# A change to a kernel

A Trainium2 kernel in raw Bass. Each change is traced through the code before it is run; then its result is given, and at the end why.

## The inputs

From the reference program:

~~~python
D_MODEL = 1024
BATCH = 1
SEQ = 512
DEPTH = 1
GRID_W = 64
CTX_LEN = 256
EPS = 1e-6
ROPE_BASE = 10000.0
Q_BLOCK = 128
N_MOD = 6
S5_WIDTH = D_MODEL // 4
S5_GROUP = 16
S5_GROUPS = S5_WIDTH // S5_GROUP
S5_STATE = 64
S5_DT_MIN = 0.001
S5_DT_MAX = 0.1
DIFF_HEADS = 4
DIFF_HEAD_DIM = 64
DIFF_V_DIM = 2 * DIFF_HEAD_DIM
DIFF_QK_WIDTH = DIFF_HEADS * 2 * DIFF_HEAD_DIM
DIFF_WIDTH = DIFF_HEADS * DIFF_V_DIM
DIFF_SCALE = DIFF_HEAD_DIM ** -0.5
MLA_HEADS = 4
MLA_Q_RANK = D_MODEL // 4
MLA_KV_RANK = D_MODEL // 8
MLA_NOPE = 64
MLA_ROPE = 32
MLA_V = 64
MLA_WIDTH = MLA_HEADS * MLA_V
MLA_SCALE = (MLA_NOPE + MLA_ROPE) ** -0.5
MIX_WIDTH = S5_WIDTH + DIFF_WIDTH + MLA_WIDTH
IN_SIZES = (S5_WIDTH, DIFF_QK_WIDTH, DIFF_QK_WIDTH, DIFF_WIDTH, MLA_Q_RANK, MLA_KV_RANK, MLA_ROPE)
IN_WIDTH = sum(IN_SIZES)
MOE_GROUPS = 4
MOE_PER_GROUP = 8
MOE_EXPERTS = MOE_GROUPS * MOE_PER_GROUP
MOE_TOP_K = 2
MOE_HIDDEN = D_MODEL // 2
kernel_name = "hybrid_s5_diffattn_mla_hmoe_dit"
~~~

The reference program's inputs, by name, type and shape:

~~~text
x: float32 [1, 512, 1024]
c: float32 [1, 1024]
ctx: float32 [1, 256, 1024]
c_ctx: float32 [1024]
w_mod: float32 [1, 1024, 6144]
b_mod: float32 [1, 6144]
norm_mix_g: float32 [1, 1024]
norm_ffn_g: float32 [1, 1024]
w_in: float32 [1, 1024, 2208]
s5_a_re: float32 [1, 2, 16, 64]
s5_a_im: float32 [1, 2, 16, 64]
s5_log_step: float32 [1, 2, 16]
s5_b_re: float32 [1, 2, 16, 64, 16]
s5_b_im: float32 [1, 2, 16, 64, 16]
s5_c_re: float32 [1, 2, 16, 16, 64]
s5_c_im: float32 [1, 2, 16, 16, 64]
s5_d: float32 [1, 256]
s5_w_glu: float32 [1, 256, 256]
s5_b_glu: float32 [1, 256]
diff_lambda: float32 [1, 4, 64]
diff_subln_g: float32 [1, 128]
mla_q_norm_g: float32 [1, 256]
mla_w_uq: float32 [1, 256, 384]
mla_kv_norm_g: float32 [1, 128]
mla_w_ukv: float32 [1, 128, 512]
w_out: float32 [1, 1024, 1024]
moe_w_group: float32 [1, 1024, 4]
moe_b_group: float32 [1, 4]
moe_w_router: float32 [1, 1024, 32]
moe_b_router: float32 [1, 32]
moe_w1: float32 [1, 32, 1024, 512]
moe_w3: float32 [1, 32, 1024, 512]
moe_w2: float32 [1, 32, 512, 1024]
final_norm_g: float32 [1024]
~~~

## The kernel

This version passes the check below. Parts that the changes do not touch are left out, as marked.

~~~python
import math
from contextlib import ExitStack
import concourse.bass as bass
from concourse import mybir
F32 = mybir.dt.float32
I32 = mybir.dt.int32
ALU = mybir.AluOpType
ACT = mybir.ActivationFunctionType
AX = mybir.AxisListType
P = 128
D = 1024
KD = D // P
LAT, CTX = 512, 256
TOK = CTX + LAT
NT, NCT = TOK // P, CTX // P
NLT = LAT // P
# ... lines 17 to 19 left out
S5W, GRP, NG, NS = 256, 16, 16, 64
NPAIR = NG // 2
CH = 8
NCH = TOK // CH
NCC = CTX // CH
NCL = LAT // CH
NPOW = CH + 1
# ... lines 27 to 30 left out
QRANK, KVRANK = 256, 128
DSCALE = DHD ** -0.5
MSCALE = MQ ** -0.5
LAM_INIT = 0.8 - 0.6 * math.exp(-0.3 * 0)
NE, EPG, NGR = 32, 8, 4
TOPK = 2
NBLK = NE + (LAT * TOPK - NE) // P
# ... lines 38 to 42 left out
R_SD, R_BGLU, R_QN, R_KVN, R_SUB, R_ARE, R_AIM, NROW = 80, 82, 84, 86, 87, 88, 104, 120
M_SH, M_SC, M_G, F_SH, F_SC, F_G = range(6)
# ... lines 45 to 48 left out
    ins = [("in", Z_Q - S5W, S5W), ("in", Z_Q, 512), ("in", Z_K, 512), ("in", Z_V, 512), ("in", Z_M, Z_ALL - Z_M)]
    return mod(0) + ins + mod(1) + mod(2) + [("out", 0), ("out", 1)]
def build(nc, a, out):
    ctx = ExitStack()
    sems = {}
    def sem(name):
        if name not in sems:
            sems[name] = ctx.enter_context(nc.semaphore(name))
        return sems[name]
# ... lines 58 to 64 left out
        def settle(self):
            self.eng.wait_ge(self.sem, self.n)
    with ctx:
        def sb(name, shape, dt=F32):
            return ctx.enter_context(nc.sbuf_tensor(name, shape, dt))
        RING = 3
        W = sb("W", [P, RING, 4096])
        HTR = sb("HTR", [P, 6144])
        QKV = sb("QKV", [P, 8192])
        MP = sb("MP", [P, 7168])
        S5R = sb("S5R", [P, 9984])
        ZR = sb("ZR", [P, 1984])
        CST = sb("CST", [P, 3 * P])
        ident, ones, tri = CST[:, 0:P], CST[:, P:2 * P], CST[:, 2 * P:3 * P]
# ... lines 79 to 83 left out
        modc = sb("modc", [P, 48, 2])
        gmc = sb("gmc", [P, KD, 2])
        gfc = sb("gfc", [P, KD])
# ... lines 87 to 104 left out
        QR = sb("QR", [P, 2, 512])
        io_i = sb("io_i", [P, NBLK], I32)
# ... lines 107 to 117 stand in the diff
            return PS[:, 512 * b + off:512 * b + off + n]
        hT = HTR[:, :].rearrange("p (k t) -> p k t", k=KD)
# ... lines 120 to 134 left out
        UT = S5R[:, 0:1536].rearrange("p (h j c) -> p h j c", h=2, j=CH)
        UU = S5R[:, 1536:3072].rearrange("p (g c) -> p g c", g=NG)
        yacc = S5R[:, 3072:4096].rearrange("p (g c) -> p g c", g=NG)
        CL = S5R[:, 4096:6400].rearrange("p (r q k n) -> p r q k n", r=2, q=NPAIR, k=NPOW)
        PBT = S5R[:, 6400:8448].rearrange("p (r q s) -> p r q s", r=2, q=NPAIR)
        TPL = S5R[:, 6400:8448].rearrange("p (g m) -> p g m", g=NG)
# ... lines 141 to 149 left out
        HH = MP[:, X0 + 3072:X0 + 3072 + 2 * NPAIR * (NCH + 1)].rearrange("p (r q c) -> p r q c", r=2, q=NPAIR)
# ... lines 151 to 159 left out
        GF = QKV[:, 4096:5120]
# ... lines 161 to 164 left out
        hg = S5R[:, 2048:3072]
        hgT = S5R[:, 3072:4096].rearrange("p (k s) -> p k s", k=KD)
# ... lines 167 to 173 stand in the diff
        mask = rt[:, 144:272].rearrange("p (t e) -> p t e", t=NLT)
        oneh = rt[:, 272:528].rearrange("p (k t e) -> p k t e", k=TOPK, t=NLT)
        emsk = rt[:, 528:656].rearrange("p (t e) -> p t e", t=NLT)
# ... lines 177 to 185 stand in the diff
        junk = rt[:, 2304:3328]
        junk2 = HTR[:, 4096:5120]
# ... lines 188 to 193 stand in the diff
        u_d = dram("u_d", [2 * P, CH, NCH])
        k_d = dram("k_d", [2, 2 * GRP, NPAIR, KW])
# ... lines 196 to 215 stand in the diff
        zi = {w: n for n, w in enumerate(ztiles)}
        turns = [w for w in ztiles if w[0] in ("q", "k", "m", "uq", "ukv")]
# ... lines 218 to 233 left out
        for g, b0 in ((1, 1), (2, 10)):
# ... lines 235 to 240 left out
        def used(n):
            what = plan[n]
            if what[0] == "out":
                return sem("op"), 2 * NLT
            if what[0] == "in":
                kind = "uqkvm"[[Z_Q - S5W, Z_Q, Z_K, Z_V, Z_M].index(what[1])]
                return sem("z"), max(i for w, i in zi.items() if w[0] == kind) + 1
            return sem("mod_used"), KD // 2 * what[1] + what[2] + 1
        block = ctx.enter_context(nc.Block())
        @block.sync
        def _(sp):
# ... lines 252 to 256 left out
            for n, what in enumerate(plan):
# ... lines 258 to 267 left out
                if what[0] == "mod":
                    _, g, r = what
                    src = a["w_mod"][0][2 * P * r:2 * P * (r + 1), 2048 * g:2048 * (g + 1)]
                    sp.dma_start(mslot(n), src.rearrange("(k p) n -> p k n", p=P)).then_inc(sem(f"ring_in{n % RING}"), 16)
# ... lines 272 to 275 left out
                    src = a["w_out"][0][:, 512 * what[1]:512 * (what[1] + 1)]
                sp.dma_start(wslot(n, src.shape[1]), src.rearrange("(k p) n -> p k n", p=P)).then_inc(
# ... lines 278 to 306 stand in the diff
                    sp.dma_start(yk_of[t][:, k, :], pair_d[k * LAT + t * P:k * LAT + (t + 1) * P, :]).then_inc(
                        sem(f"tile_in{t}"), 16)
            for t in range(NLT):
                sp.wait_ge(*((sem("fin"), t + 1) if t < 2 else (sem("fin_v"), t - 1)))
                sp.dma_start(out[0, t * P:(t + 1) * P, :], XN[:, t, :]).then_inc(sem("out_done"), 16)
            sp.wait_ge(sem("out_done"), 16 * NLT)
        @block.gpsimd
        def _(pool):
# ... lines 315 to 321 left out
                               pattern=[[-1, P]], channel_multiplier=1).then_inc(sem("ident"), 1)
# ... lines 323 to 339 left out
            st(pool.iota(io_i[:, :], pattern=[[1, NBLK]], base=0, channel_multiplier=0))
            for k in range(TOPK):
# ... lines 342 to 347 stand in the diff
            pool.memset(S5R[0:2 * GRP, 4096:4096 + 7 * NPAIR * GRP], 0.0).then_inc(sem("kz"), 1)
# ... lines 349 to 356 left out
            for r, name in enumerate(("s5_c_re", "s5_c_im")):
                for twice in range(2):
                    small(cn[:, 4 * r:4 * r + 4, NS * twice:NS * (twice + 1)],
# ... lines 360 to 365 stand in the diff
            small(wukv[:, :], a["mla_w_ukv"][0], "small_in")
# ... lines 367 to 371 left out
            for h in range(2):
                pool.dma_start(u_d[h * P:(h + 1) * P], UT[:, h]).then_inc(sem("u_out"), 16)
# ... lines 374 to 388 left out
            pool.wait_ge(sem("yacc"), 4)
            yv = y_d.rearrange("(g n) j c -> j n g c", n=GRP)
            for j in range(CH):
                pool.dma_start(yv[j], yacc[GRP * j:GRP * (j + 1)]).then_inc(sem("y_out"), 16)
# ... lines 393 to 398 stand in the diff
            pool.wait_ge(sem("xh_out"), 16 * NLT)
            pool.wait_ge(sem("xhf_tr"), NLT)
            pool.memset(hg, 0.0).then_inc(sem("hg_clear"), 1)
            pool.wait_ge(sem("slots_clear"), 16)
            for k in range(TOPK):
                pool.wait_ge(sem("pos_k"), k + 1)
                for t in range(NLT):
                    pool.indirect_dma_start(slot_d, bass.IndirectOffsetOnAxis(pos_k[:, k, t:t + 1], 0),
                                            pair_i[:, k, t, :], None, bounds_check=NBLK * P - 1,
                                            oob_is_err=False).then_inc(sem("slot_out"), 16)
            pool.wait_ge(sem("slot_out"), 16 * TOPK * NLT)
            pool.dma_start(slots[:, :, :], slot_d.rearrange("(r b) c -> r b c", r=P)).then_inc(sem("slot_in"), 16)
# ... lines 411 to 417 stand in the diff
                if not isinstance(count, int):
                    cell = cells.setdefault(sm.name, len(cells) + 1)
                    pool.tensor_tensor(held[:, cell:cell + 1], held[:, 0:1], held[:, 0:1], ALU.add)
            def entry(b, c):
                return slots[:, b:b + 1, c] if isinstance(b, int) else slots[:, bass.ds(b, 1), c]
            def gather(b):
                pool.tensor_copy(gidx[:, :], entry(b, 0)).then_inc(sem("gidx"), 1)
# ... lines 425 to 451 stand in the diff
                pool.wait_ge(sem("normed"), t + 1)
                pool.tensor_tensor(XN[:, t, :], XN[:, t, :], fng, ALU.mult).then_inc(sem("fin"), 1)
        @block.tensor
        def _(pe):
            mm, tr = pe.matmul, pe.transpose
            pe.wait_ge(sem("ident"), 1)
            pe.wait_ge(sem("c_in"), 32)
            tr(bank(1, R_BMOD), rows[0:R_BMOD, :], ident[0:R_BMOD, 0:R_BMOD]).then_inc(sem("c_t"), 1)
# ... lines 460 to 469 left out
                ins.then_inc(sem("mod_used"), 1)
# ... lines 471 to 478 left out
                    pe.wait_ge(sem("hT_a"), t - 2)
                    pe.wait_ge(sem("hT_d"), t - 2)
# ... lines 481 to 486 left out
            tr(bank(0, NROW), rows[0:NROW, :], ident[0:NROW, 0:NROW]).then_inc(sem("cols_t"), 1)
            pe.wait_ge(sem("lsb"), 1)
            tr(bank(7, 16), lsb[:, :, :].rearrange("p g s -> p (g s)"), ident[0:16, 0:16]).then_inc(sem("ls_t"), 1)
# ... lines 490 to 493 left out
            mod_rows(0, 3, 6)
# ... lines 495 to 502 stand in the diff
                    pe.wait_ge(sem("z_free"), n - 3)
# ... lines 504 to 512 stand in the diff
                ins.then_inc(sem("z"), 1)
# ... lines 514 to 517 left out
            pe.wait_ge(sem("bc"), 1)
# ... lines 519 to 558 left out
                    pe.wait_ge(sem("yacc"), 2)
# ... lines 560 to 593 left out
            def s5_outputs(d):
# ... lines 595 to 611 stand in the diff
            for t in range(NCT, NT):
# ... lines 613 to 635 left out
            pe.wait_ge(sem("yacc"), 4)
# ... lines 637 to 756 left out
            pe.wait_ge(sem("mask"), 1)
            for t in range(NLT):
# ... lines 759 to 831 stand in the diff
            def small(dst, src, name):
# ... lines 833 to 854 left out
                act.wait_ge(sem("mod_used"), KD // 2 * (g + 1))
# ... lines 856 to 878 left out
                ins.then_inc(sem("hT_a"), 1)
# ... lines 880 to 994 left out
            act.wait_ge(sem("gfc"), 1)
            for t in range(NLT):
                act.wait_ge(sem("xn"), 2 * t + 2)
                root_ms(XN[:, t, :], D, sml[:, 32 + t:33 + t], "xn_ms", junk2)
                if t >= 1:
                    for t2 in ([t - 1] if t < NLT - 1 else [t - 1, t]):
                        act.wait_ge(sem("xhf_tr"), t2 + 1)
                        for k in range(4):
                            ins = A(hfT[:, k, t2 * P:(t2 + 1) * P], bank(4 + 2 * (t2 % 2), P, k * P), ACT.Identity,
                                    scale=gfc[:, k:k + 1], bias=modc[:, 8 * F_SH + k, 0:1])
                        ins.then_inc(sem("hfT_a"), 1)
            act.wait_ge(sem("g_in"), 1)
            A(gra, gra, ACT.Exp).then_inc(sem("g_exp"), 1)
# ... lines 1008 to 1041 stand in the diff
            for t in range(NLT):
                act.wait_ge(sem("x_out"), t + 1)
# ... lines 1044 to 1047 left out
        def _(dve):
            V = nc.vector
            st = Chain(dve, "dve_steps")
            tt, ts, stt, cp = V.tensor_tensor, V.tensor_scalar, V.scalar_tensor_tensor, V.tensor_copy
            def bc(ap, n, axis):
                x = ap.unsqueeze(axis)
                shape = list(x.shape)
                shape[axis] = n
                return x.to_broadcast(shape)
# ... lines 1057 to 1127 left out
            dve.wait_ge(sem("modc"), 1)
# ... lines 1129 to 1133 left out
            for t in range(NT):
# ... lines 1135 to 1139 left out
                ins.then_inc(sem("hT_d"), 1)
            dve.wait_ge(sem("ct_t"), 1)
            ctv = PS[:, 3072:4096].rearrange("p (i q g n) -> p i q g n", i=8, q=4, g=2)
            for g2 in range(2):
                s = slice(NS * g2, NS * g2 + NS)
                for i in range(8):
                    r, d, hf = i // 4, i // 2 % 2, i % 2
                    ins = cp(BC[s, 2 + r, NPAIR * d + 4 * hf:NPAIR * d + 4 * hf + 4, :], ctv[s, i, :, g2, :])
# ... lines 1148 to 1157 stand in the diff
            def s5_setup(d, between=lambda i: None):
                q0 = NPAIR * d
# ... lines 1160 to 1234 left out
                    dve.wait_ge(sem("bc"), 1)
# ... lines 1236 to 1281 left out
                    dve.wait_ge(sem("yy"), 2 * d + h + 1)
# ... lines 1283 to 1285 left out
                        cp(dst, src).then_inc(sem("yacc"), 1)
                    else:
                        tt(dst, src, dst, ALU.add).then_inc(sem("yacc"), 1)
# ... lines 1289 to 1433 left out
                            ALU.mult).then_inc(sem("gfc"), 1)
# ... lines 1435 to 1470 left out
            dve.wait_ge(sem("gfc"), 1)
# ... lines 1472 to 1484 left out
            st(ts(tri_inc[0:NE, :], ident[0:NE, 0:NE], 1.0, None, ALU.mult))
# ... lines 1486 to 1491 stand in the diff
            st.settle()
# ... lines 1493 to 1522 left out
            first_max(oneh[:, 1], emsk, NE, wts[:, 6, :], ra)
# ... lines 1524 to 1535 stand in the diff
            st(ts(wts[:, 2, :], wts[:, 4, :], 1.0, None, ALU.add))
# ... lines 1537 to 1539 left out
            st(V.reciprocal(wts[:, 0, :], wts[:, 3, :]))
# ... lines 1541 to 1554 stand in the diff
                st(ts(blk, pos, -(P - 1) / 2.0, 1.0 / P, ALU.add, ALU.mult))
                st(ts(pos, pos, float(NBLK), None, ALU.mult))
                st.settle()
                st(ts(blk, blk, MAGIC, MAGIC, ALU.add, ALU.subtract))
# ... lines 1559 to 1598 stand in the diff
            for t in range(NLT):
                dve.wait_ge(sem(f"tile_in{t}"), 16 + 16 * TOPK)
# ... lines 1601 to 1603 left out
                stt(XN[:, t, :], y1, wts[:, 1, t:t + 1], XN[:, t, :], ALU.mult, ALU.add).then_inc(sem("x_out"), 1)
# ... lines 1605 to 1631 left out
~~~

## The check

Each version is built for the chip and then run in the instruction-level simulator with its race detector on. The run must end, and the outputs must be finite and agree with the reference within bounds. A version can fail by a data race, a semaphore race, a deadlock, NaN or inf, wrong values, a read of memory that it has not written, or a refusal by the build. The simulator fills memory that was never written with NaN and refuses most reads of bytes that still belong to an earlier tile.

## Change 1, to the kernel above

~~~diff
--- before.py
+++ after.py
@@ -107,11 +107,10 @@
         io_f = sb("io_f", [P, NBLK])
         pair_i = sb("pair_i", [P, TOPK, NLT, 2], I32)
         slots = sb("slots", [P, NBLK, 2], I32)
-        btab = sb("btab", [1, NBLK + 1], I32)
+        btab = sb("btab", [1, NBLK + 2], I32)
         pos_k = sb("pos_k", [P, TOPK, NLT], I32)
         gidx = sb("gidx", [P, 1], I32)
         sidx = sb("sidx", [P, 1], I32)
-        sidx_last = sb("sidx_last", [P, 1], I32)
         held = sb("held", [1, 8])
         PS = ctx.enter_context(nc.psum_tensor("PS", [P, 4096], F32))
         def bank(b, n=512, off=0):
@@ -167,7 +166,6 @@
         hid = S5R[:, 4096:4608]
         hidT = S5R[:, 4608:5120].rearrange("p (k s) -> p k s", k=4)
         ysb = S5R[:, 5120:6144]
-        ysb_last = S5R[:, 6656:7680]
         sg = S5R[:, 6144:6656]
         rt = S5R[:, 6656:9984]
         logit = rt[:, 0:144].rearrange("p (t e) -> p t e", t=NLT)
@@ -177,9 +175,13 @@
         ra = rt[:, 656:784].rearrange("p (t e) -> p t e", t=NLT)
         rb = rt[:, 784:912].rearrange("p (t e) -> p t e", t=NLT)
         tri_inc, tri128 = rt[:, 1000:1032], rt[:, 1032:1064]
-        nb_b, nbv, endv = rt[:, 1064:1192], rt[:, 1192:1193], rt[:, 1193:1194]
-        nbt = rt[:, 1194:1198]
-        cmpb = rt[:, 1200:1200 + NBLK + 1]
+        fb_b, hb_b = rt[:, 1064:1192], rt[:, 1320:1448]
+        fhv, endv = rt[:, 1192:1194], rt[:, 1194:1196]
+        nbt, left = rt[:, 1196:1200], rt[:, 1448:1449]
+        cmpf, cmph = rt[:, 1456:1456 + NBLK], rt[:, 1200:1200 + NBLK + 2]
+        triI128, rest128 = rt[:, 1504:1536], rt[:, 1536:1568]
+        tdb = rt[:, 1576:1640]
+        wexp, nful = rt[:, 1568:1569], rt[:, 1569:1570]
         goh = rt[:, 1260:1276].rearrange("p (t g) -> p t g", t=NLT)
         gra = rt[:, 1276:1292].rearrange("p (t g) -> p t g", t=NLT)
         gidxf = rt[:, 1292:1308].rearrange("p (t g) -> p t g", t=NLT)
@@ -188,6 +190,7 @@
         rp = MP[:, 5648:6672].rearrange("p (i n) -> p i n", i=4)
         jk = MP[:, 6672:6928]
         wts = sb("wts", [P, 8, NLT])
+        fcp = sb("fcp", [P, 2, KD])
         yk_of = [buf[:, 2048 * i:2048 * i + 2048].rearrange("p (k d) -> p k d", k=TOPK) for buf in (MP, HTR) for i in range(2)]
         def dram(name, shape, dt=F32):
             return nc.dram_tensor(name, shape, dt).ap()
@@ -196,20 +199,20 @@
         y_d = dram("y_d", [2 * P, CH, NCL])
         xh_d = dram("xh_d", [LAT, D])
         slot_d = dram("slot_d", [NBLK * P, 2], I32)
-        pair_d = dram("pair_d", [TOPK * LAT, D])
+        pair_d = dram("pair_d", [TOPK * LAT + 1, D])
+        perm_d = dram("perm_d", [2, D])
         plan = stream_plan()
         NL = len(plan)
         at = {what: n for n, what in enumerate(plan)}
-        W1S, W3S, W2S = NL % RING, (NL + 1) % RING, (NL + 2) % RING
-        w1s = W[:, W1S, :].rearrange("p (k h) -> p k h", k=KD)
-        w3s = W[:, W3S, :].rearrange("p (k h) -> p k h", k=KD)
-        w2s = W[:, W2S, :].rearrange("p (k d) -> p k d", k=4)
-        w2_last = W[:, W1S, :].rearrange("p (k d) -> p k d", k=4)
+        KH = KD // 2
+        w13 = W[:, 0:2, :].rearrange("p m (k h) -> p m k h", k=KD)
+        w2s = W[:, 2, :].rearrange("p (k d) -> p k d", k=4)
         def wslot(n, width=512):
             return W[:, n % RING, 0:KD * width].rearrange("p (k n) -> p k n", k=KD)
         def mslot(n):
             return W[:, n % RING, :].rearrange("p (k n) -> p k n", k=2)
-        ztiles = [("u", h) for h in range(4)]
+        U_ORDER = (0, 2, 1, 3)
+        ztiles = [("u", h) for h in U_ORDER]
         ztiles += [("q", t) for t in range(NCT, NT)] + [("k", t) for t in range(NT)]
         ztiles += [("v", t) for t in range(NT)] + [("m", t) for t in range(NT)]
         ztiles += [("uq", t) for t in range(NCT, NT)] + [("ukv", t) for t in range(NT)]
@@ -278,29 +281,48 @@
                     sem(f"ring_in{n % RING}"), 16)
             sp.wait_ge(sem("b6"), six_n[("o", DH - 1)] + 1)
             sp.dma_start(fng, a["final_norm_g"].partition_broadcast(P)).then_inc(sem("fng_in"), 16)
+            def load13(e, m, piece):
+                src = a["moe_w1" if m == 0 else "moe_w3"][0]
+                src = src[e:e + 1] if isinstance(e, int) else src[bass.ds(e, 1)]
+                src = src.rearrange("e (p k) n -> p (e k) n", k=KD)[:, KH * piece:KH * (piece + 1), :]
+                sp.dma_start(w13[:, m, KH * piece:KH * (piece + 1), :], src).then_inc(sem(f"w13_in{piece}"), 16)
+            def load2(e):
+                src = a["moe_w2"][0]
+                src = src[e:e + 1] if isinstance(e, int) else src[bass.ds(e, 1)]
+                sp.dma_start(w2s, src.rearrange("e (p k) n -> p (e k) n", k=4)).then_inc(sem("w2_in"), 16)
+            slot_free = [NL - 1 - (NL - 1 - m) % RING for m in range(RING)]
+            sp.wait_ge(*used(slot_free[1]))
+            load13(0, 1, 0)
+            load13(0, 1, 1)
+            sp.wait_ge(*used(slot_free[0]))
+            load13(0, 0, 0)
+            load13(0, 0, 1)
+            sp.wait_ge(*used(slot_free[2]))
+            load2(0)
             sp.wait_ge(sem("routed"), 1)
-            last2 = sp.value_load(btab[0:1, NBLK:NBLK + 1], min_val=LAT * TOPK // P - 2, max_val=NBLK - 2)
-            def load(dst, name, b, used, loaded, count):
-                e = sp.value_load(btab[0:1, b:b + 1] if isinstance(b, int) else btab[0:1, bass.ds(b, 1)],
-                                  min_val=0, max_val=NE - 1)
-                if used is not None:
-                    sp.wait_ge(sem(used), count)
-                src = a[name][0][bass.ds(e, 1)].rearrange("e (k p) n -> p (e k) n", p=P)
-                sp.dma_start(dst, src).then_inc(sem(loaded), 16)
-            sp.wait_ge(*used(NL - 3))
-            load(w1s, "moe_w1", 0, None, "w1_in", 0)
-            sp.wait_ge(*used(NL - 2))
-            sp.wait_ge(sem("hg_in"), 16)
-            load(w3s, "moe_w3", 0, None, "w3_in", 0)
-            sp.wait_ge(*used(NL - 1))
-            load(w2s, "moe_w2", 0, None, "w2_in", 0)
-            load(w1s, "moe_w1", 1, "w1_used", "w1_in", 1)
-            load(w3s, "moe_w3", 1, "w3_used", "w3_in", 1)
-            with sp.Fori(2, last2 + 2) as b:
-                load(w1s, "moe_w1", b, "w1_used", "w1_in", b)
-                load(w3s, "moe_w3", b, "w3_used", "w3_in", b)
-                load(w2s, "moe_w2", b - 1, "w2_used", "w2_in", b - 1)
-            load(w2_last, "moe_w2", last2 + 1, "w1_used", "w2_last", last2 + 2)
+            nful = sp.value_load(btab[0:1, NBLK:NBLK + 1], min_val=0, max_val=NBLK - 5) + 2
+            nblk = sp.value_load(btab[0:1, NBLK + 1:NBLK + 2], min_val=0, max_val=NBLK - 5) + 5
+            def expert(b):
+                return sp.value_load(btab[0:1, b:b + 1] if isinstance(b, int) else btab[0:1, bass.ds(b, 1)],
+                                     min_val=0, max_val=NE - 1)
+            def next13(b):
+                e = expert(b)
+                for piece in range(2):
+                    sp.wait_ge(sem("w13_used"), 2 * b + piece - 1)
+                    for m in range(2):
+                        load13(e, m, piece)
+            def next2(b):
+                e = expert(b)
+                sp.wait_ge(sem("w2_used"), b)
+                load2(e)
+            next13(1)
+            with sp.Fori(2, nful + 1) as b:
+                next13(b)
+                next2(b - 1)
+            next2(nful)
+            with sp.Fori(nful + 1, nblk) as b:
+                next13(b)
+                next2(b)
             sp.wait_ge(sem("moe_done"), 1)
             for t in range(NLT):
                 for k in range(TOPK):
@@ -342,6 +364,9 @@
                 st(pool.iota(pair_i[:, k, :, 0], pattern=[[P, NLT]], base=0, channel_multiplier=1))
                 st(pool.iota(pair_i[:, k, :, 1], pattern=[[P, NLT]], base=k * LAT, channel_multiplier=1))
             st(pool.memset(slots[:, :, :], SLOT_NONE))
+            st.settle()
+            st(pool.memset(slots[0:1, :, 0], 0))
+            st(pool.memset(slots[0:1, :, 1], TOPK * LAT))
             st.settle()
             pool.memset(epsb[:, :], EPS).then_inc(sem("consts"), 1)
             pool.dma_start(slot_d.rearrange("(r b) c -> r b c", r=P), slots[:, :, :]).then_inc(sem("slots_clear"), 16)
@@ -360,6 +385,7 @@
                           a[name][0].rearrange("d (h g) n p -> (g n) (d h) p", h=2), "cn_in")
             for r, name in enumerate(("s5_b_re", "s5_b_im")):
                 small(BC[:, r], a[name][0].rearrange("d (q g) p n -> (g p) (d q) n", g=2), "b_in")
+            pool.wait_ge(sem("mod_used"), KD // 2)
             small(GM[:, :], a["b_mod"][0][M_G * D:(M_G + 1) * D].partition_broadcast(P), "gm_in")
             small(wglu[:, :, :], a["s5_w_glu"][0].rearrange("(k p) n -> p k n", p=P), "small_in")
             small(wuq[:, :, :], a["mla_w_uq"][0].rearrange("(k p) n -> p k n", p=P), "small_in")
@@ -393,6 +419,13 @@
             pool.wait_ge(sem("y_out"), 16 * CH)
             for h in range(2):
                 pool.dma_start(YT[:, h], y_d[h * P:(h + 1) * P]).then_inc(sem("y_in"), 16)
+            pool.wait_ge(sem("gfc"), 1)
+            with nc.allow_non_contiguous_dma(reason="two columns of 1024"):
+                pool.dma_start(perm_d[0].rearrange("(k p) -> p k", p=P), gfc[:, :]).then_inc(sem("perm_out"), 16)
+                pool.dma_start(perm_d[1].rearrange("(k p) -> p k", p=P), modc[:, 8 * F_SH:8 * F_SH + KD, 0]).then_inc(
+                    sem("perm_out"), 16)
+            pool.wait_ge(sem("perm_out"), 32)
+            pool.dma_start(fcp[:, :, :], perm_d.rearrange("r (p k) -> p r k", p=P)).then_inc(sem("perm_in"), 16)
             for t in range(NLT):
                 pool.wait_ge(sem("xhf"), t + 1)
                 pool.dma_start(xh_d[t * P:(t + 1) * P, :], xhf[:, t, :]).then_inc(sem("xh_out"), 16)
@@ -411,7 +444,7 @@
             pool.wait_ge(sem("slot_in"), 16)
             pool.wait_ge(sem("routed"), 1)
             pool.wait_ge(sem("hg_clear"), 1)
-            last2 = pool.value_load(btab[0:1, NBLK:NBLK + 1], min_val=LAT * TOPK // P - 2, max_val=NBLK - 2)
+            nblk = pool.value_load(btab[0:1, NBLK + 1:NBLK + 2], min_val=0, max_val=NBLK - 5) + 5
             cells = {}
             def hold(sm, count):
                 pool.wait_ge(sm, count)
@@ -425,27 +458,27 @@
                 hold(sem("gidx"), b + 1)
                 pool.indirect_dma_start(hg, None, xh_d, bass.IndirectOffsetOnAxis(gidx[:, 0:1], 0),
                                         bounds_check=LAT - 1, oob_is_err=False).then_inc(sem("hg_in"), 16)
-            def scatter(b, ysb=ysb, sidx=sidx, last=False):
-                if not isinstance(b, int) and not last:
+            def scatter(b):
+                if not isinstance(b, int):
                     hold(sem("y_sc"), 16 * b)
                 pool.tensor_copy(sidx[:, :], entry(b, 1)).then_inc(sem("sidx"), 1)
                 hold(sem("sidx"), b + 1)
                 hold(sem("ysb"), 2 * b + 2)
                 pool.indirect_dma_start(pair_d, bass.IndirectOffsetOnAxis(sidx[:, 0:1], 0), ysb, None,
-                                        bounds_check=TOPK * LAT - 1, oob_is_err=False).then_inc(sem("y_sc"), 16)
+                                        bounds_check=TOPK * LAT, oob_is_err=False).then_inc(sem("y_sc"), 16)
             gather(0)
             hold(sem("hg_tr"), 1)
             gather(1)
             hold(sem("hg_tr"), 2)
             gather(2)
             scatter(0)
-            with pool.Fori(1, last2) as b:
+            with pool.Fori(1, nblk - 2) as b:
                 hold(sem("hg_tr"), b + 2)
                 gather(b + 2)
                 scatter(b)
-            scatter(last2)
-            scatter(last2 + 1, ysb_last, sidx_last, True)
-            hold(sem("y_sc"), 16 * (last2 + 2))
+            scatter(nblk - 2)
+            scatter(nblk - 1)
+            hold(sem("y_sc"), 16 * nblk)
             pool.memset(gidx[:, :], 0).then_inc(sem("moe_done"), 1)
             pool.wait_ge(sem("fng_in"), 16)
             for t in range(2):
@@ -495,8 +528,6 @@
             turn_mod(0, 7)
             for t in range(3, NT):
                 turn_tokens(t)
-            pe.wait_ge(sem("hT_a"), NT)
-            pe.wait_ge(sem("hT_d"), NT)
             def z_bank(w):
                 n = zi[w]
                 if n >= 4:
@@ -504,9 +535,11 @@
                 return bank(n % 4)
             n = at[("in", 0, S5W)]
             ring_wait(n)
-            for h in range(4):
+            for h in U_ORDER:
                 dst = z_bank(("u", h))
                 t0, nt = (0, 512) if h % 2 == 0 else (512, 256)
+                pe.wait_ge(sem("hT_a"), (t0 + nt) // P)
+                pe.wait_ge(sem("hT_d"), (t0 + nt) // P)
                 for k in range(KD):
                     ins = mm(dst[:, 0:nt], wslot(n, S5W)[:, k, (h // 2) * P:(h // 2 + 1) * P], hT[:, k, t0:t0 + nt],
                              start=(k == 0), stop=(k == KD - 1))
@@ -595,17 +628,20 @@
                 pe.wait_ge(sem("t_in"), 16 * CH * (d + 1))
                 pe.wait_ge(sem("hh"), d + 1)
                 k0, c0 = (1, NCC - 1) if d == 0 else (0, NCC + 1)
-                for g2 in range(2):
-                    if d == 1:
-                        pe.wait_ge(sem("yacc"), 2)
-                    s = slice(NS * g2, NS * g2 + NS)
+                if d == 1:
+                    pe.wait_ge(sem("yacc"), 2)
+                for q in range(NPAIR):
+                    for g2 in range(2):
+                        mm(bank(7 - g2, NCL, q * NCL), TPL[:, 2 * q + g2, :], UU[:, 2 * q + g2, NCC:NCH], start=(q == 0),
+                           stop=False, skip_group_check=True)
+                for r in range(2):
                     for q in range(NPAIR):
-                        dst = bank(7 - g2, NCL, q * NCL)
-                        mm(dst, TPL[:, 2 * q + g2, :], UU[:, 2 * q + g2, NCC:NCH], start=True, stop=False)
-                        for r in range(2):
-                            ins = mm(dst, CL[s, r, q, k0:k0 + CH, :].rearrange("p k n -> p (k n)"),
-                                     HH[s, r, q, c0:c0 + NCL], start=False, stop=(r == 1))
-                    ins.then_inc(sem("yy"), 1)
+                        for g2 in range(2):
+                            s = slice(NS * g2, NS * g2 + NS)
+                            ins = mm(bank(7 - g2, NCL, q * NCL), CL[s, r, q, k0:k0 + CH, :].rearrange("p k n -> p (k n)"),
+                                     HH[s, r, q, c0:c0 + NCL], start=False, stop=(r == 1), skip_group_check=True)
+                            if r == 1 and q == NPAIR - 1:
+                                ins.then_inc(sem("yy"), 1)
             for t in range(NCT, NT):
                 project("q", t)
             s5_kernel(0)
@@ -759,73 +795,95 @@
                 ins = mm(PS[0:NE, 2560:2561], mask[:, t, :], ones[:, 0:1], start=(t == 0), stop=(t == NLT - 1))
             ins.then_inc(sem("cnt"), 1)
             pe.wait_ge(sem("nb"), 1)
-            mm(PS[0:NE, 2562:2563], tri_inc[0:NE, :], nbv[0:NE, 0:1], start=True, stop=True).then_inc(sem("ends"), 1)
+            ends = PS[0:NE, 2562:2564]
+            mm(ends, tri_inc[0:NE, :], fhv[0:NE, :], start=True, stop=False)
+            mm(ends[:, 1:2], ones[0:NE, 0:NE], fhv[0:NE, 0:1], start=False, stop=True).then_inc(sem("ends"), 1)
             for t in range(NLT):
                 dst = bank(6, NE, t * NE)
-                mm(dst, nb_b[0:NE, :], tri128[0:NE, :], start=True, stop=False)
+                mm(dst, fb_b[0:NE, :], tri128[0:NE, :], start=True, stop=False)
                 for t2 in range(t):
                     mm(dst, ones, mask[:, t2, :], start=False, stop=False)
-                ins = mm(dst, tri, mask[:, t, :], start=False, stop=True)
-            ins.then_inc(sem("place"), 1)
+                mm(dst, tri, mask[:, t, :], start=False, stop=True)
+            mm(bank(6, NE, 128), fb_b[0:NE, :], triI128[0:NE, :], start=True, stop=True)
+            mm(bank(6, NE, 160), fb_b[0:NE, :], rest128[0:NE, :], start=True, stop=False)
+            mm(bank(6, NE, 160), hb_b[0:NE, :], tri128[0:NE, :], start=False, stop=True).then_inc(sem("place"), 1)
             pe.wait_ge(sem("cmp"), 1)
-            mm(PS[0:1, 3584:3584 + NBLK + 1], ones[0:NE, 0:1], cmpb[0:NE, :], start=True, stop=True).then_inc(sem("bt"), 1)
+            mm(PS[0:1, 3584:3584 + NBLK + 2], ones[0:NE, 0:1], cmph[0:NE, :], start=True, stop=False)
+            mm(PS[0:1, 3584:3584 + NBLK], wexp[0:NE, :], cmpf[0:NE, :], start=False, stop=True).then_inc(sem("bt"), 1)
             pe.wait_ge(sem("routed"), 1)
-            last2 = pe.value_load(btab[0:1, NBLK:NBLK + 1], min_val=LAT * TOPK // P - 2, max_val=NBLK - 2)
+            nful = pe.value_load(btab[0:1, NBLK:NBLK + 1], min_val=0, max_val=NBLK - 5) + 2
+            nblk = pe.value_load(btab[0:1, NBLK + 1:NBLK + 2], min_val=0, max_val=NBLK - 5) + 5
             def turn_rows(b):
                 pe.wait_ge(sem("hg_in"), 16 * b + 16)
                 if not isinstance(b, int) or b >= 1:
                     pe.wait_ge(sem("hgT_a"), b)
                     pe.wait_ge(sem("hgT_d"), b)
                 for k in range(KD):
-                    ins = tr(bank(k // 4, P, (k % 4) * P), hg[:, k * P:(k + 1) * P], ident)
+                    ins = tr(bank(k // 4, P, (k % 4) * P), hg.rearrange("p (q k) -> p k q", k=KD)[:, k, :], ident)
                 ins.then_inc(sem("hg_tr"), 1)
-            def up(b):
+            def up(b, half):
                 pe.wait_ge(sem("hgT_a"), b + 1)
                 pe.wait_ge(sem("hgT_d"), b + 1)
                 if not isinstance(b, int) or b >= 1:
                     pe.wait_ge(sem("hid"), b)
-                pe.wait_ge(sem("w1_in"), 16 * b + 16)
-                for k in range(KD):
-                    ins = mm(bank(2), hgT[:, k, :], w1s[:, k, :], start=(k == 0), stop=(k == KD - 1))
-                ins.then_inc(sem("w1_used"), 1)
-                pe.wait_ge(sem("w3_in"), 16 * b + 16)
-                for k in range(KD):
-                    ins = mm(bank(3), hgT[:, k, :], w3s[:, k, :], start=(k == 0), stop=(k == KD - 1))
-                ins.then_inc(sem("w3_used"), 1)
-            def turn_hid(b):
+                for piece in range(2):
+                    pe.wait_ge(sem(f"w13_in{piece}"), 32 * b + 32)
+                    for k in range(KH * piece, KH * (piece + 1)):
+                        for m in range(2):
+                            if half:
+                                r = slice(64 * m, 64 * m + 64)
+                                ins = mm(PS[r, 1024:1536].rearrange("p (m h) -> p m h", m=2), hgT[:, k, 0:64],
+                                         w13[:, :, k, 256 * m:256 * m + 256], start=(k == 0), stop=(k == KD - 1))
+                            else:
+                                ins = mm(bank(2 + m), hgT[:, k, :], w13[:, m, k, :], start=(k == 0), stop=(k == KD - 1))
+                    ins.then_inc(sem("w13_used"), 1)
+            def turn_hid(b, half):
                 pe.wait_ge(sem("hid"), b + 1)
                 for k in range(4):
-                    ins = tr(bank(4, P, k * P), hid[:, k * P:(k + 1) * P], ident)
+                    if half:
+                        ins = tr(PS[0:64, 2048 + k * P:2048 + (k + 1) * P], hid[:, 0:256].rearrange("p (q k) -> p k q", k=4)[:, k, :],
+                                 ident)
+                    else:
+                        ins = tr(bank(4, P, k * P), hid.rearrange("p (q k) -> p k q", k=4)[:, k, :], ident)
                 ins.then_inc(sem("hid_t"), 1)
-            def down(b, w2s=w2s, b0=5, last=False):
-                pe.wait_ge(sem("hidT"), b + 1)
-                if last:
-                    pe.wait_ge(sem("w2_last"), 16)
+            def down(b, half):
+                pe.wait_ge(sem("hidT_a"), b + 1)
+                pe.wait_ge(sem("hidT_d"), b + 1)
+                pe.wait_ge(sem("w2_in"), 16 * b + 16)
+                if not isinstance(b, int) or b >= 1:
+                    pe.wait_ge(sem("ysb"), 2 * b)
+                if half:
+                    for k in range(4):
+                        for n in range(2):
+                            ins = mm(PS[64 * n:64 * n + 64, 2560:3072], hidT[:, k, 0:64],
+                                     w2s[:, k, 512 * n:512 * (n + 1)], start=(k == 0), stop=(k == 3))
                 else:
-                    pe.wait_ge(sem("w2_in"), 16 * b + 16)
-                    if not isinstance(b, int) or b >= 1:
-                        pe.wait_ge(sem("ysb"), 2 * b)
-                for n in range(2):
-                    for k in range(4):
-                        ins = mm(bank(b0 + n), hidT[:, k, :], w2s[:, k, 512 * n:512 * (n + 1)], start=(k == 0), stop=(k == 3))
+                    for n in range(2):
+                        for k in range(4):
+                            ins = mm(bank(5 + n), hidT[:, k, :], w2s[:, k, 512 * n:512 * (n + 1)], start=(k == 0), stop=(k == 3))
                 ins.then_inc(sem("w2_used"), 1)
             turn_rows(0)
-            up(0)
+            up(0, False)
             turn_rows(1)
-            turn_hid(0)
-            up(1)
-            turn_rows(2)
-            down(0)
-            turn_hid(1)
-            with pe.Fori(2, last2 + 1) as b:
-                up(b)
+            turn_hid(0, False)
+            with pe.Fori(1, nful) as b:
+                up(b, False)
                 turn_rows(b + 1)
-                down(b - 1)
-                turn_hid(b)
-            up(last2 + 1)
-            down(last2)
-            turn_hid(last2 + 1)
-            down(last2 + 1, w2_last, 0, True)
+                down(b - 1, False)
+                turn_hid(b, False)
+            up(nful, True)
+            turn_rows(nful + 1)
+            down(nful - 1, False)
+            turn_hid(nful, True)
+            down(nful, True)
+            with pe.Fori(nful + 1, nblk - 1) as b:
+                up(b, True)
+                turn_rows(b + 1)
+                turn_hid(b, True)
+                down(b, True)
+            up(nblk - 1, True)
+            turn_hid(nblk - 1, True)
+            down(nblk - 1, True)
         @block.scalar
         def _(act):
             A = nc.scalar.activation
@@ -1008,34 +1066,43 @@
             act.wait_ge(sem("e_in"), 1)
             A(wts[:, 4, :], wts[:, 4, :], ACT.Exp).then_inc(sem("e_exp"), 1)
             act.wait_ge(sem("routed"), 1)
-            last2 = act.value_load(btab[0:1, NBLK:NBLK + 1], min_val=LAT * TOPK // P - 2, max_val=NBLK - 2)
+            act.wait_ge(sem("perm_in"), 16)
+            nful = act.value_load(btab[0:1, NBLK:NBLK + 1], min_val=0, max_val=NBLK - 5) + 2
+            nblk = act.value_load(btab[0:1, NBLK + 1:NBLK + 2], min_val=0, max_val=NBLK - 5) + 5
             def rows_T(b):
                 act.wait_ge(sem("hg_tr"), b + 1)
                 for k in range(4):
-                    ins = A(hgT[:, k, :], bank(0, P, k * P), ACT.Identity, scale=gfc[:, k:k + 1],
-                            bias=modc[:, 8 * F_SH + k, 0:1])
+                    ins = A(hgT[:, k, :], bank(0, P, k * P), ACT.Identity, scale=fcp[:, 0, k:k + 1], bias=fcp[:, 1, k:k + 1])
                 ins.then_inc(sem("hgT_a"), 1)
-            def silu(b):
-                act.wait_ge(sem("w1_used"), b + 1)
+            def silu(b, half):
+                n = 256 if half else 512
+                act.wait_ge(sem("w13_used"), 2 * b + 2)
                 if not isinstance(b, int) or b >= 1:
                     act.wait_ge(sem("hid"), b)
-                A(sg, bank(2), ACT.Silu).then_inc(sem("sg"), 1)
-            def hidden_T(b):
+                A(sg[:, 0:n], bank(2, n), ACT.Silu).then_inc(sem("sg"), 1)
+            def hidden_T(b, half):
                 act.wait_ge(sem("hid_t"), b + 1)
-                A(hidT.rearrange("p k s -> p (k s)"), bank(4), ACT.Copy).then_inc(sem("hidT"), 1)
+                if not isinstance(b, int) or b >= 1:
+                    act.wait_ge(sem("w2_used"), b)
+                if half:
+                    A(hidT[0:64, :, 0:64], PS[0:64, 2048:2560].rearrange("p (k s) -> p k s", k=4)[:, :, 0:64], ACT.Copy).then_inc(
+                        sem("hidT_a"), 1)
+                else:
+                    A(hidT[:, 0:2, :].rearrange("p k s -> p (k s)"), bank(4, 256), ACT.Copy).then_inc(sem("hidT_a"), 1)
             rows_T(0)
-            silu(0)
+            silu(0, False)
             rows_T(1)
-            hidden_T(0)
-            silu(1)
-            rows_T(2)
-            hidden_T(1)
-            with act.Fori(2, last2 + 1) as b:
-                silu(b)
+            hidden_T(0, False)
+            with act.Fori(1, nful) as b:
+                silu(b, False)
                 rows_T(b + 1)
-                hidden_T(b)
-            silu(last2 + 1)
-            hidden_T(last2 + 1)
+                hidden_T(b, False)
+            with act.Fori(nful, nblk - 1) as b:
+                silu(b, True)
+                rows_T(b + 1)
+                hidden_T(b, True)
+            silu(nblk - 1, True)
+            hidden_T(nblk - 1, True)
             def scale(t):
                 act.wait_ge(sem("f_root"), t + 1)
                 A(XN[:, t, :], XN[:, t, :], ACT.Copy, scale=sml[:, 44 + t:45 + t]).then_inc(sem("normed"), 1)
@@ -1148,10 +1215,10 @@
                     if (g2, i) != (1, 7):
                         st(ins)
             ins.then_inc(sem("bc"), 1)
-            for h in range(4):
-                dve.wait_ge(sem("z"), h + 1)
+            for n, h in enumerate(U_ORDER):
+                dve.wait_ge(sem("z"), n + 1)
                 c0, nc_ = (0, 64) if h % 2 == 0 else (64, 32)
-                cp(UT[:, h // 2, :, c0:c0 + nc_], bank(h, nc_ * CH).rearrange("p (c j) -> p j c", j=CH)).then_inc(
+                cp(UT[:, h // 2, :, c0:c0 + nc_], bank(n, nc_ * CH).rearrange("p (c j) -> p j c", j=CH)).then_inc(
                     sem("z_free"), 1)
             st(V.memset(ZR[:, 0:512], 0.0))
             s5p_b = MP[:, X0 + 4352:X0 + 4608]
@@ -1486,6 +1553,10 @@
             st(ts(tri128[0:NE, :], tri[0:NE, 0:NE], float(P), None, ALU.mult))
             st.settle()
             st(tt(tri_inc[0:NE, :], tri_inc[0:NE, :], tri[0:NE, 0:NE], ALU.add))
+            st(ts(wexp[0:NE], ident[0:NE, NE - 1:NE], -float(NE), 1.0, ALU.mult, ALU.add))
+            st.settle()
+            st(ts(triI128[0:NE, :], tri_inc[0:NE, :], float(P), None, ALU.mult))
+            st(ts(rest128[0:NE, :], tri_inc[0:NE, :], -float(P), float(P), ALU.mult, ALU.add))
             dve.wait_ge(sem("small_in"), 16 * 7)
             dve.wait_ge(sem("logits"), 1)
             st(tt(logit, bank(0, 144).rearrange("p (t e) -> p t e", t=NLT), bc(brt[:, :], NLT, 1), ALU.add))
@@ -1524,12 +1595,20 @@
             tt(mask, oneh[:, 0], oneh[:, 1], ALU.add).then_inc(sem("mask"), 1)
             tt(wts[:, 4, :], wts[:, 6, :], wts[:, 5, :], ALU.subtract).then_inc(sem("e_in"), 1)
             dve.wait_ge(sem("cnt"), 1)
+            cnt = PS[0:NE, 2560:2561]
             for i in range(LAT // P):
-                st(ts(nbt[0:NE, i:i + 1], PS[0:NE, 2560:2561], float(P * i), None, ALU.is_gt))
-            st.settle()
-            st(V.tensor_reduce(nbv[0:NE], nbt[0:NE, :], AX.X, ALU.add))
-            st.settle()
-            cp(nb_b[0:NE, :], nbv[0:NE].to_broadcast([NE, P])).then_inc(sem("nb"), 1)
+                st(ts(nbt[0:NE, i:i + 1], cnt, float(P * i + 64), None, ALU.is_gt))
+            st.settle()
+            st(V.tensor_reduce(left[0:NE], nbt[0:NE, :], AX.X, ALU.add))
+            st.settle()
+            st(tt(fhv[0:NE, 0:1], left[0:NE], ident[0:NE, 0:1], ALU.max))
+            st.settle()
+            st(stt(left[0:NE], fhv[0:NE, 0:1], -float(P), cnt, ALU.mult, ALU.add))
+            st(cp(fb_b[0:NE, :], fhv[0:NE, 0:1].to_broadcast([NE, P])))
+            st.settle()
+            st(ts(fhv[0:NE, 1:2], left[0:NE], 0.0, None, ALU.is_gt))
+            st.settle()
+            cp(hb_b[0:NE, :], fhv[0:NE, 1:2].to_broadcast([NE, P])).then_inc(sem("nb"), 1)
             dve.wait_ge(sem("g_exp"), 1)
             dve.wait_ge(sem("e_exp"), 1)
             st(V.tensor_reduce(wts[:, 3, :], gra, AX.X, ALU.add))
@@ -1541,14 +1620,26 @@
             st.settle()
             st(tt(wts[:, 1, :], wts[:, 4, :], wts[:, 0, :], ALU.mult))
             dve.wait_ge(sem("ends"), 1)
-            st(cp(endv[0:NE], PS[0:NE, 2562:2563]))
-            st.settle()
-            st(ts(cmpb[0:NE, 0:NBLK], io_f[0:NE, :], endv[0:NE], None, ALU.is_ge))
-            cp(cmpb[0:NE, NBLK:NBLK + 1], nbv[0:NE]).then_inc(sem("cmp"), 1)
+            st(cp(endv[0:NE], PS[0:NE, 2562:2564]))
+            st.settle()
+            st(ts(cmpf[0:NE], io_f[0:NE, :], endv[0:NE, 0:1], None, ALU.is_ge))
+            st(ts(cmph[0:NE, 0:NBLK], io_f[0:NE, :], endv[0:NE, 1:2], None, ALU.is_ge))
+            st(cp(cmph[0:NE, NBLK:NBLK + 1], fhv[0:NE, 0:1]))
+            st.settle()
+            tt(cmph[0:NE, NBLK + 1:NBLK + 2], fhv[0:NE, 0:1], fhv[0:NE, 1:2], ALU.add).then_inc(sem("cmp"), 1)
             dve.wait_ge(sem("place"), 1)
+            placed = bank(6, NLT * NE).rearrange("p (t e) -> p t e", t=NLT)
+            st(cp(tdb, bank(6, 2 * NE, 128)))
+            st.settle()
+            st(tt(emsk, placed, bc(tdb[:, 0:NE], NLT, 1), ALU.is_ge))
+            st.settle()
+            st(tt(emsk, emsk, bc(tdb[:, NE:], NLT, 1), ALU.mult))
+            st.settle()
+            st(tt(emsk, emsk, placed, ALU.add))
+            st.settle()
             for k in range(TOPK):
                 pos, blk = rb[:, k, 0:NLT], rb[:, 2 + k, 0:NLT]
-                st(tt(ra, oneh[:, k], bank(6, NLT * NE).rearrange("p (t e) -> p t e", t=NLT), ALU.mult))
+                st(tt(ra, oneh[:, k], emsk, ALU.mult))
                 st.settle()
                 st(V.tensor_reduce(pos, ra, AX.X, ALU.add))
                 st.settle()
@@ -1559,40 +1650,70 @@
                 st.settle()
                 stt(pos_k[:, k, :], blk, -float(P * NBLK - 1), pos, ALU.mult, ALU.add).then_inc(sem("pos_k"), 1)
             dve.wait_ge(sem("bt"), 1)
-            st(cp(btab[:, 0:NBLK], PS[0:1, 3584:3584 + NBLK]))
-            ts(btab[:, NBLK:], PS[0:1, 3584 + NBLK:3584 + NBLK + 1], -2.0, None, ALU.add).then_inc(sem("routed"), 1)
+            st(ts(nful[0:1], PS[0:1, 3584 + NBLK:3584 + NBLK + 1], -2.0, 0.0, ALU.add, ALU.max))
+            st(ts(left[0:1], PS[0:1, 3584 + NBLK + 1:3584 + NBLK + 2], -5.0, None, ALU.add))
+            st(ts(btab[:, 0:NBLK], PS[0:1, 3584:3584 + NBLK], float(NE - 1), None, ALU.min))
+            st.settle()
+            st(cp(btab[:, NBLK:NBLK + 1], nful[0:1]))
+            st.settle()
+            tt(btab[:, NBLK + 1:NBLK + 2], nful[0:1], left[0:1], ALU.max).then_inc(sem("routed"), 1)
             dve.wait_ge(sem("routed"), 1)
-            last2 = dve.value_load(btab[0:1, NBLK:NBLK + 1], min_val=LAT * TOPK // P - 2, max_val=NBLK - 2)
+            dve.wait_ge(sem("perm_in"), 16)
+            n_full = dve.value_load(btab[0:1, NBLK:NBLK + 1], min_val=0, max_val=NBLK - 5) + 2
+            n_blk = dve.value_load(btab[0:1, NBLK + 1:NBLK + 2], min_val=0, max_val=NBLK - 5) + 5
             def rows_T(b):
                 dve.wait_ge(sem("hg_tr"), b + 1)
                 for k in range(4, KD):
-                    ins = ts(hgT[:, k, :], bank(1, P, (k - 4) * P), gfc[:, k:k + 1], modc[:, 8 * F_SH + k, 0:1],
-                             ALU.mult, ALU.add)
+                    ins = ts(hgT[:, k, :], bank(1, P, (k - 4) * P), fcp[:, 0, k:k + 1], fcp[:, 1, k:k + 1], ALU.mult, ALU.add)
                 ins.then_inc(sem("hgT_d"), 1)
-            def hidden(b):
+            def hidden(b, half):
                 dve.wait_ge(sem("sg"), b + 1)
-                dve.wait_ge(sem("w3_used"), b + 1)
-                tt(hid, sg, bank(3), ALU.mult).then_inc(sem("hid"), 1)
-            def results(b, ysb=ysb, last=False):
+                if half:
+                    tt(hid[:, 0:256], sg[:, 0:256], bank(2, 256, 256), ALU.mult).then_inc(sem("hid"), 1)
+                else:
+                    tt(hid, sg, bank(3), ALU.mult).then_inc(sem("hid"), 1)
+            def hidden_T(b, half):
+                dve.wait_ge(sem("hid_t"), b + 1)
+                if not isinstance(b, int) or b >= 1:
+                    dve.wait_ge(sem("w2_used"), b)
+                if half:
+                    cp(hidT[64:128, :, 0:64], PS[0:64, 2048:2560].rearrange("p (k s) -> p k s", k=4)[:, :, 64:128]).then_inc(
+                        sem("hidT_d"), 1)
+                else:
+                    cp(hidT[:, 2:4, :].rearrange("p k s -> p (k s)"), bank(4, 256, 256)).then_inc(sem("hidT_d"), 1)
+            def results(b, half):
                 dve.wait_ge(sem("w2_used"), b + 1)
-                if not last and (not isinstance(b, int) or b >= 1):
+                if not isinstance(b, int) or b >= 1:
                     dve.wait_ge(sem("y_sc"), 16 * b)
                 for n in range(2):
-                    tt(ysb[:, 512 * n:512 * n + 512], bank((0 if last else 5) + n), GF[:, 512 * n:512 * n + 512], ALU.mult).then_inc(
-                        sem("ysb"), 1)
+                    c = slice(512 * n, 512 * n + 512)
+                    if half:
+                        r = slice(64 * n, 64 * n + 64)
+                        tt(ysb[0:64, c], PS[r, 2560:3072], GF[r, c], ALU.mult).then_inc(sem("ysb"), 1)
+                    else:
+                        tt(ysb[:, c], bank(5 + n), GF[:, c], ALU.mult).then_inc(sem("ysb"), 1)
             rows_T(0)
-            hidden(0)
+            hidden(0, False)
             rows_T(1)
-            hidden(1)
-            rows_T(2)
-            results(0)
-            with dve.Fori(2, last2 + 1) as b:
-                hidden(b)
+            hidden_T(0, False)
+            with dve.Fori(1, n_full) as b:
+                hidden(b, False)
                 rows_T(b + 1)
-                results(b - 1)
-            hidden(last2 + 1)
-            results(last2)
-            results(last2 + 1, ysb_last, True)
+                results(b - 1, False)
+                hidden_T(b, False)
+            hidden(n_full, True)
+            rows_T(n_full + 1)
+            results(n_full - 1, False)
+            hidden_T(n_full, True)
+            results(n_full, True)
+            with dve.Fori(n_full + 1, n_blk - 1) as b:
+                hidden(b, True)
+                rows_T(b + 1)
+                hidden_T(b, True)
+                results(b, True)
+            hidden(n_blk - 1, True)
+            hidden_T(n_blk - 1, True)
+            results(n_blk - 1, True)
             def last_root(t):
                 dve.wait_ge(sem("f_ms"), t + 1)
                 V.reciprocal(sml[:, 44 + t:45 + t], sml[:, 40 + t:41 + t]).then_inc(sem("f_root"), 1)
~~~

### Trace

1. Hunks in order.
   - `btab` gains a column and `sidx_last` and `ysb_last` go. New scratch sits in `rt` at 1064 to 1640, and `fcp` and `perm_d` are new.
   - `pair_d` gains row 1024. `W` becomes `w13` (slots 0, 1) and `w2s` (slot 2).
   - `U_ORDER` reorders the u tiles. sp gets new loaders on `w13_in0`, `w13_in1` and `w2_in`.
   - Pool: `slots` row 0 preset, a wait before the `GM` load, the `perm_d` bounce, one scatter form.
   - PE: earlier u tiles, reordered `s5_outputs`, full/half placement, half blocks. ACT and DVE: `hidden_T` split in two, half forms, new routing arithmetic.

2. Do the new `rt` ranges collide? `cmph` is 1200:1241, `goh` to `gidxf` 1260:1308, `hb_b` 1320:1448, `left` 1448, `cmpf` 1456:1495, `triI128`/`rest128` 1504:1568, `wexp` 1568, `nful` 1569, `tdb` 1576:1640, `junk` from 2304. They are disjoint. Space grows by about 64 bytes.

3. U tiles. h=0 and h=2 hold tokens 0:512 of the two halves and go to banks 0 and 1 after `hT_a`, `hT_d` >= 4; h=1 and h=3 wait for 6. DVE reads `bank(n)` with `n` from the same order, so data match. Can banks 0 and 1 still hold tiles 4 or 5? The token turns wait for `t - 2`, a depth of three, so tiles 3, 4 and 5 use different buffers, but the bank line of `turn_tokens` is left out.

4. `s5_outputs`: `start=(q == 0)` on banks 7 and 6 clears each bank once. q=1..7 write disjoint 64-column ranges with clear bits, so they overwrite, as the Trainium skill's PSUM page allows. The r=0 and r=1 passes then add. The `g2` values use different row halves but different banks. `yy` rises on bank 7, then bank 6, as before. Closed.

5. Routing counts. Thresholds are 64, 192, 320, 448. Count 64 gives 0 full and remainder 64, a half; 65 gives 1 full and negative remainder; 192 gives 1 full and remainder 64. Expert 0 is forced to one full block by `ident[0:NE, 0:1]`, so block 0 is always expert 0, which justifies `load13(0, ...)` before `routed`. The total is at most 32 + 7 = 39, and 39 - 5 = 34 = `NBLK-5`.

6. Positions. `placed` is 128 times the full blocks before e, plus rank. If it reaches `triI128`'s product (end of e's full blocks), `rest128` adds full blocks after e, and `hb_b` with `tri128` adds halves before e. The result is 128 × (all full + halves before) + remainder rank. For a non-overflow token nothing is added. Correct.

7. Block table. For a full block `cmph` is 0 and `cmpf` counts the expert. Past the full blocks `wexp` gives 31 - 31 = 0 and `cmph` counts. Past the end, 32 is clamped to 31. `nful` = max(full, 2), `nblk` = max(total, nful + 3). A half block computed as full is still right. Each DVE dependency among `left`, `fhv`, `fb_b`, `hb_b`, `nful` has a `st.settle()` between.

8. The `ends` group starts on two columns and continues on one; the `bt` group does the same with 41 then 39 columns. In bits this is right: the second matmul adds where set. Whether a group checker objects to a column outside the matmul with `stop` is not shown.

9. Weight layouts. `hgT[q, k]` is feature 8q+k, `w13` partition p holds rows 8p+k, and `fcp` reads `(p k)`, so all agree. `perm_out` 32 is awaited before the read-back, and ACT and DVE await `perm_in`. Full `hid` uses 4q+k against `w2s` rows 4p+k.

10. Half form. Bank 2 gets rows 64m with hidden columns 256m:256m+256 of w1 then w3. The turn gives out[q, 64m+s] = hidden 256m+4q+k, whose `w2s` partition is 64m+q. ACT copies m=0 to `hidT[0:64]`, DVE m=1 to `hidT[64:128]`. `down` puts output half n on partitions 64n of bank 5, and DVE multiplies by `GF[r, c]` on the same partitions and writes `ysb[0:64, c]`. `GF` must be row-uniform, since full blocks hold arbitrary tokens. The groups in one bank lie in different quadrants, which the PSUM page says are independent.

11. sp against PE. `slot_free` has the last user of each slot. Block 1: `w13_used` >= 1, then 2. Middle b: pieces wait 2b-1 and 2b, the uses by `up(b-1)`. PE waits 32b+32, both DMAs of a piece, and the next pair cannot start before that piece is used, so the sum is unambiguous. `next2` covers 1..nful-1 in the loop, then nful, then nful+1..nblk-1, each after `w2_used` >= b. Does `next13(b)` before `next2(b-1)` lock? `up(b-1)` precedes `down(b-2)` and needs only `w2` b-2 and earlier; no cycle.

12. Pool. Gathers 0, 1, 2, then b+2 up to nblk-1; scatters 0..nblk-1. Gather b+2 needs `turn_rows(b+1)`, which needs gather b+1, issued a trip earlier. Scatter b needs `results(b)`, which needs only `turn_rows(b+2)` at most and y_sc 16b. With nblk=5, nful=2: pool loop b=1,2; PE full b=1, half 2, loop b=3, end 4. Counts meet.

13. Buffer reuse. `down(b)` waits `ysb` 2b; `hidden_T(b)` waits `w2_used` b before rewriting `hidT`. DVE's `hidden(b)` follows its `hidden_T(b-1)`, which waited `hid_t` b. `ysb` rows 64 to 127 were written by the two or more full blocks and their slots are out of bounds, so skipped. Row 0 of an empty block goes to `pair_d` row 1024, within `bounds_check=TOPK * LAT`.

14. Bank 4 now has two readers. ACT reads `bank(4, 256)` and DVE `bank(4, 256, 256)`, both released by `hid_t`, nothing ordering them; in the half form both read partitions 0:64. The PSUM page says that two engines reading one bank and quadrant together collide on the chip. The bytes are only read, so no data race in the ordinary sense; whether the simulator's detector counts reads against reads is not stated. This stays open and is the main risk.

15. The pool wait `mod_used` >= 4 precedes the `wglu`, `wuq` and `wukv` loads. A cycle would need PE's first mod group to depend on them; the printed consumers, `small_in` 16*7 on DVE before the logits, come later. Some PE lines are left out. The early `w13` load drops the `routed` and `hg_in` waits; whether other buffers alias `W` is not shown.

16. Weighing. Arithmetic, layouts, loop bounds and semaphore counts all close. Open are the read-read sharing of bank 4 (possible B) and step 8's accumulation groups (possible H). The riskiest new write is the half-block `hidT`, closed by `act.wait_ge(sem("w2_used"), b)` and its DVE twin. The forecast is a pass, with a bank conflict as the likeliest way to fail.

Verdict before the run: it passes the check (chance of passing: 71 in 100).

### Result

The version failed with a data race.

~~~text
PsumBankConflict: PSUM bank conflict (core 0): Activation READ(PS) and the earlier DVE READ(PS) both use PSUM bank 4, partitions 0-31, and nothing orders them: the earlier instruction is DVE instruction #841 and engine Activation is only synchronized with DVE instructions through #836.
Prior Instruction I-4669 : DVE TensorCopy wait:S[hid_t]>=1 out=[dt.float32@S5R_set+4864:[[9984, 128], [1, 256]]] in=[dt.float32@PS_set+2304:[[4096, 128], [1, 256]]]  update:S[hidT_d]++1
Current Instruction I-3104 : ACT Activation wait:S[hid_t]>=1 out=[dt.float32@S5R_set+4608:[[9984, 128], [1, 256]]] in=[dt.float32@PS_set+2048:[[4096, 128], [1, 256]], 0, 1, 0] func=ActivationFunctionType.Copy  update:S[hidT_a]++1
~~~

## Trying a fix

Step 14 found it: ACT's `bank(4, 256)` copy, I-3104 at offset 2048, and DVE's `bank(4, 256, 256)` copy, I-4669 at offset 2304, both start from `hid_t` >= 1. The half form also shares this bank, so one wait before DVE's branch orders both forms.

~~~diff
--- before.py
+++ after.py
@@ -1675,4 +1675,5 @@
             def hidden_T(b, half):
                 dve.wait_ge(sem("hid_t"), b + 1)
+                dve.wait_ge(sem("hidT_a"), b + 1)
                 if not isinstance(b, int) or b >= 1:
                     dve.wait_ge(sem("w2_used"), b)
~~~

ACT signals `hidT_a` when its copy completes, so DVE reads bank 4 only afterwards. ACT's `hidden_T(b)` needs `hid_t` and `w2_used` b, never DVE's copy of block b, so no cycle arises. Its next increment follows `down(b)`, which awaits `hidT_d`, so the count cannot race. Bank 2 in the half form is already ordered by `sg`. The remaining risk is a fault in the half blocks, which this early stop hid. Chance of passing: 77 in 100.

The patched version passed the check.

The run confirms that ordering the two copies clears the check, the half form included; the patched version was not run on a chip. The patch cures the fault: each DVE copy now follows ACT's copy of the same block. It gives up the overlap of the two copies but keeps the split of the work between the engines. No other printed place needs the same mending.

## Why change 1 failed

The deciding rule comes from the Trainium skill's PSUM page and from the message: two engines on one bank and quadrant must be ordered, reads against reads included and disjoint columns included. Before the change ACT alone read `bank(4)` here, which protected these lines.

A chip can be harmed as well. The PSUM page measured ScalarE-read with VectorE-read raising `PSUM_COLLISION` on 20/20 executes when the streams overlapped, mostly with wrong data. Overlap is likely in the failing version, since both copies start on one increment; not run on a chip.

The trace in hindsight. Step 14 found the exact pair, with "nothing ordering them", but left it open as the main risk: "The bytes are only read, so no data race in the ordinary sense; whether the simulator's detector counts reads against reads is not stated". The check's list does not name a PSUM bank conflict, but the PSUM page that the step cited says that reads against reads are included. Two equal `hid_t` waits with no wait between the engines were reason enough to forecast a failure before the run. Step 16 then ranked this certain missing order as "possible" and forecast a pass.

The change's `rows_T` pair uses separate banks 0 and 1, so the same split does no harm there.

Step 13 checked the reuse of `hidT`, `hid` and `ysb`, not the shared source bank, which only step 14 took up. The second doubt, step 8's accumulation groups, stands unchanged in the patched version, so it was no fault for the check.

To carry over. When a change splits one PSUM read between ScalarE and VectorE, check that the two parts lie in different banks or different 32-partition quadrants, or that a wait orders them; disjoint columns and read-only access do not help. The same check is due for any two engines' accesses to PSUM, reads or writes.
